# A change to a kernel

A Trainium2 kernel in raw Bass for eight cores. Each change is traced through the code before it is run; then its result is given, and at the end why.

## The inputs

From the reference program:

~~~python
D_MODEL = 1024
BATCH = 4
SEQ = 4096
DEPTH = 1
CHUNK = 64
SSM_INNER = 1024
SSM_HEAD_DIM = 64
SSM_HEADS = SSM_INNER // SSM_HEAD_DIM
SSM_GROUPS = 2
SSM_STATE = 128
SSM_CONV = 4
SSM_CONV_DIM = SSM_INNER + 2 * SSM_GROUPS * SSM_STATE
LRU_WIDTH = 1024
LRU_BLOCKS = 16
LRU_BLOCK = LRU_WIDTH // LRU_BLOCKS
LRU_CONV = 4
LRU_C = 8.0
FFN_DIM = 3072
FFN_CONV = 3
N_BRANCHES = 2
RMS_EPS = 1e-6
IN_SPLITS = (
    SSM_INNER,
    SSM_INNER + SSM_CONV_DIM,
    SSM_INNER + SSM_CONV_DIM + SSM_HEADS,
    SSM_INNER + SSM_CONV_DIM + SSM_HEADS + LRU_WIDTH,
    SSM_INNER + SSM_CONV_DIM + SSM_HEADS + 2 * LRU_WIDTH,
)
N_IN = SSM_INNER + SSM_CONV_DIM + SSM_HEADS + 2 * LRU_WIDTH + N_BRANCHES * D_MODEL
def setup_inputs(seed: int = 0) -> dict:
    key = jax.random.key(seed)
    ks = jax.random.split(key, 32)
    L = DEPTH
    f32 = jnp.float32
    def nrm(k, shape, scale):
        return jax.random.normal(k, shape, f32) * scale
    def gain(k, shape):
        return 1.0 + 0.05 * jax.random.normal(k, shape, f32)
    dt0 = jnp.exp(jax.random.uniform(ks[8], (L, SSM_HEADS), f32, np.log(1e-3), np.log(1e-1)))
    a_c = jax.random.uniform(ks[16], (L, LRU_WIDTH), f32, 0.9, 0.999)
    a0 = a_c ** (1.0 / LRU_C)
    return {
        "x": nrm(ks[0], (BATCH, SEQ, D_MODEL), 1.0),
        "mix_pre_norm": gain(ks[1], (L, D_MODEL)),
        "mix_post_norm": gain(ks[2], (L, D_MODEL)),
        "w_in": nrm(ks[3], (L, D_MODEL, N_IN), D_MODEL ** -0.5),
        "ssm_conv_w": nrm(ks[4], (L, SSM_CONV, SSM_CONV_DIM), SSM_CONV ** -0.5),
        "ssm_conv_b": nrm(ks[5], (L, SSM_CONV_DIM), 0.02),
        "ssm_dt_bias": dt0 + jnp.log(-jnp.expm1(-dt0)),
        "ssm_a_log": jnp.log(jax.random.uniform(ks[6], (L, SSM_HEADS), f32, 1.0, 16.0)),
        "ssm_d": 1.0 + 0.1 * jax.random.normal(ks[7], (L, SSM_HEADS), f32),
        "ssm_norm": gain(ks[9], (L, SSM_INNER)),
        "w_proj_ssm": nrm(ks[10], (L, SSM_INNER, D_MODEL), SSM_INNER ** -0.5),
        "lru_conv_w": nrm(ks[11], (L, LRU_CONV, LRU_WIDTH), LRU_CONV ** -0.5),
        "lru_conv_b": nrm(ks[12], (L, LRU_WIDTH), 0.02),
        "lru_wr": nrm(ks[13], (L, LRU_BLOCKS, LRU_BLOCK, LRU_BLOCK), LRU_BLOCK ** -0.5),
        "lru_br": nrm(ks[14], (L, LRU_BLOCKS, LRU_BLOCK), 0.02),
        "lru_wi": nrm(ks[15], (L, LRU_BLOCKS, LRU_BLOCK, LRU_BLOCK), LRU_BLOCK ** -0.5),
        "lru_bi": nrm(ks[17], (L, LRU_BLOCKS, LRU_BLOCK), 0.02),
        "lru_lambda": jnp.log(a0) - jnp.log1p(-a0),
        "w_proj_lru": nrm(ks[18], (L, LRU_WIDTH, D_MODEL), LRU_WIDTH ** -0.5),
        "gate_b": nrm(ks[19], (L, N_BRANCHES, D_MODEL), 0.02),
        "w_out": nrm(ks[20], (L, D_MODEL, D_MODEL), D_MODEL ** -0.5),
        "ffn_pre_norm": gain(ks[21], (L, D_MODEL)),
        "ffn_post_norm": gain(ks[22], (L, D_MODEL)),
        "w_ffn_up": nrm(ks[23], (L, D_MODEL, 2 * FFN_DIM), D_MODEL ** -0.5),
        "ffn_conv_w": nrm(ks[24], (L, FFN_CONV, 2 * FFN_DIM), FFN_CONV ** -0.5),
        "ffn_conv_b": nrm(ks[25], (L, 2 * FFN_DIM), 0.02),
        "w_ffn_down": nrm(ks[26], (L, FFN_DIM, D_MODEL), FFN_DIM ** -0.5),
    }
~~~

## The kernel

This version passes the check below. Parts that the changes do not touch are left out, as marked.

~~~python
import contextlib
import numpy as np
import ml_dtypes
import concourse.bass as bass
import concourse.mybir as mybir
from concourse.bass_utils import run_bass_kernel_spmd
F32 = mybir.dt.float32
BF16 = mybir.dt.bfloat16
AF = mybir.ActivationFunctionType
ALU = mybir.AluOpType
D = 1024
NIN = 6672
FF = 3072
T = 512
NJ = T // 128
EPS = 1e-6
NSLOT = 4
O_CWS, O_CBS, O_CWL, O_CBL, O_BR, O_BI, O_LAM, O_GB, O_CWF, O_CBF, NCV = 0, 48, 60, 92, 100, 108, 116, 124, 140, 284, 332
R_PN1, R_PN2, R_SN, R_W1, R_W2, R_DTB, R_ALOG, R_D, NRB = 0, 1024, 2048, 3072, 4096, 5120, 5136, 5152, 5168
C_A, C_C4, C_C8, C_SP, C_HB, C_HG, C_LNH, C_EPS, C_EPS4, C_A8, NCST = 0, 16, 24, 32, 40, 56, 72, 73, 74, 75, 203
Q_N1, R_N1, Q_N2, R_N2, Q_O, R_O, Q_G, R_G, Q_D, S_D, R_DN, NST = 0, 4, 8, 13, 18, 23, 28, 36, 44, 52, 56, 60
HALO = 4
MODES = ["S", "S", "S", "H", "F", "F", "F", "F"]
XB_PAIRS = [(8, 9), (10, 11), (0, 1), (2, 3), (4, 5), (6, 7)]
XB_LAST = 6
# ... lines 26 to 51 left out
    def up(self, sem, *event, by=1):
        self.n[sem] = self.n.get(sem, 0) + by
        self.at[event] = (sem, self.n[sem])
        return self.sems.get(sem), by
    def same(self, event, as_event):
        self.at[event] = self.at[as_event]
    def on(self, *event):
        if self.known is None:
            return None, 0
        sem, value = self.known[event]
        return self.sems[sem], value
# ... lines 63 to 69 left out
        self.do = engine
        self.past = {}
    def wait_ge(self, sem, value):
        if sem is None or self.past.get(id(sem), 0) >= value:
            return
        self.past[id(sem)] = value
        self.do.wait_ge(sem, value)
# ... lines 77 to 83 left out
def build_program():
# ... lines 85 to 87 left out
    F0 = MODES.index("F")
# ... lines 89 to 99 left out
    d_ident = nc.dram_tensor("ident", [128, 288], BF16, kind="ExternalInput").ap()
# ... lines 101 to 105 left out
    def sb(name, shape, dtype):
        return es.enter_context(nc.sbuf_tensor("s_" + name, list(shape), dtype))
    cvec = sb("cvec", [128, NCV], F32)
    rowb = sb("rowb", [128, NRB], F32)
    consts = sb("ident", [128, 288], BF16)
    ident = consts[:, 0:128]
# ... lines 112 to 118 left out
    cst = sb("cst", [128, NCST], F32)
# ... lines 120 to 124 left out
    lru_h = sb("lru_h", [128, 8], F32)
# ... lines 126 to 147 left out
    xsT = [regA[:, 4096 + c * T:4096 + (c + 1) * T] for c in range(8)]
    mergedT = regA[:, 4096:8192].rearrange("p (c t) -> p c t", t=T)
    xs_tok = [regA[:, 8192 + j * 1024:8192 + (j + 1) * 1024] for j in range(NJ)]
    fT = regA[:, :].rearrange("p (c t) -> p c t", t=T)
    regB = sb("regB", [128, 8 * T], BF16)
    y_bT = regB[:, :].rearrange("p (c t) -> p c t", t=T)
# ... lines 154 to 160 stand in the diff
    dtv = sb("dtv", [128, 4, 16], F32)
    dec = sb("dec", [128, 4, 16], F32)
    exb = sb("exb", [128, 3, 4, 16], F32)
    exps = [sb(f"exps{i}", [128, 4, 128], F32) for i in range(4)]
# ... lines 165 to 178 left out
    bank = [pair[i // 2][:, i % 2, :] for i in range(8)]
    bankb = [b.bitcast(BF16) for b in bank]
    resident = {g: slots[g[1]] if g[0] == "xb" else slots[3] if g[1] == 0 else y_aT for g in RESIDENT}
    tally = Tally()
    up, on = tally.up, tally.on
    where = {}
# ... lines 185 to 192 left out
        return y_bT if ti in (1, 3) else hT
    def x_of(n, ti, j):
        return two(j) if n == 1 and ti > F0 else x_tok[j][:]
    def xb_acc(ti, u):
        i = [u in p for p in XB_PAIRS].index(True)
        if ti < F0:
            return spare[i % 3][:, (u % 2) * T:(u % 2 + 1) * T]
        return gen[:, 2 * (i % 4) + u % 2, :]
    def xb_pr(ti, i):
        if ti == 0:
            return (i + 2) % 4
        return 3 - i % 2 if ti < F0 else i % 4
    def xcf(ch):
# ... lines 206 to 213 stand in the diff
        if m < 4:
            return x_tok[m][:, k * T:(k + 1) * T]
        return gen[:, {4: 6, 5: 8, 6: 0, 7: 4}[m] + k, :]
    def f_acc(c, k):
        return gen[:, 4 + 2 * (c % 4) + k, :]
    def two_of(j):
        return gen[0:2, 8:10, :] if j == HALO else gen[:, 2 * j:2 * j + 2, :]
    def rows_of(j):
        return slice(0, 2) if j == HALO else slice(0, 128)
    def x_halo():
        return gen[0:2, 10:12, :]
# ... lines 225 to 262 left out
    def pe_program(pe):
        frees = {}
        def take(b, at, *freed):
            for event in frees.get(b, ()):
                pe.wait_ge(*on(*event))
            frees[b] = freed
            where[at] = b
            return bank[b]
# ... lines 271 to 290 left out
        def dt_in(ti, b):
            take(b, ("dt", ti), ("dt_b", ti))
            pe.wait_ge(*on("nm_c", 1, ti, NJ - 1))
            pe.wait_ge(*on("wdt"))
            for j in range(NJ):
                for kc in range(8):
                    mm = pe.do.matmul(bank[b][:, j * 16:(j + 1) * 16], hT_of(ti)[:, kc, j * 128:(j + 1) * 128], wdt[:, kc, :],
                                      start=(kc == 0), stop=(kc == 7))
            mm.then_inc(*up("p_norm", "dt", ti))
        def decays(ti, b):
# ... lines 301 to 312 left out
        def sums(ti, b):
            take(b, ("at", ti), ("at_r", ti))
            pe.wait_ge(*on("dt_a", ti))
            js = full_chunks(ti)
            for j in js:
                mm = pe.do.matmul(bank[b][:, j * 128:(j + 1) * 128], adt8[:, j, :], U, start=True, stop=True)
            mm.then_inc(*up("p_norm", "at", ti))
        def xb_pair(ti, i, w):
            u0, u1 = XB_PAIRS[i]
            for u in (u0, u1):
                b = 2 * xb_pr(ti, i) + u % 2
                take(b, ("xb", ti, u), ("xb_free", ti, u0))
                if MODES[ti] == "S" and u0 == 10:
# ... lines 326 to 329 left out
        def lx_pair(ti, p, w, pr):
            for ch in (2 * p, 2 * p + 1):
                b = 2 * pr + ch % 2
                take(b, ("lx", ti, ch), ("lx_free", ti, 2 * p))
# ... lines 334 to 340 stand in the diff
            pe.wait_ge(*on("xcb", ti, ch))
            pe.do.matmul(bank[2 * pr], bd[:, ch, :], xcb[ch % 2][:], start=True, stop=True)
            pe.do.matmul(bank[2 * pr + 1], bd[:, 8 + ch, :], xcb[ch % 2][:], start=True, stop=True).then_inc(*up("p_lru", "ri", ti, ch))
        def ly_pair(ti, p, w, pr):
            for ch in (2 * p, 2 * p + 1):
                b = 2 * pr + ch % 2
                take(b, ("ly", ti, ch), ("ly_g", ti, ch))
                fm(bank[b], w, (ch % 4) * 128, hT_of(ti), slice(0, T)).then_inc(*up("p_in", "ly", ti, ch))
        def z_chunk(ti, j, h, k, w, b):
            take(b, ("z", ti, j, h), ("z_s", ti, j, h))
# ... lines 351 to 354 left out
        def to_tokens(ti, j, b):
            take(b, ("xst", ti, j), ("xs_c", ti, j))
            pe.wait_ge(*on("xb_fn", ti, XB_LAST + 1))
            for c in range(8):
                mm = pe.do.transpose(bankb[b][:, c * 128:(c + 1) * 128], xsT[c][:, j * 128:(j + 1) * 128], ident)
            mm.then_inc(*up("p_ssd", "xst", ti, j))
            take(b + 1, ("bt", ti, j), ("b_c", ti, j))
            for g in range(2):
                mm = pe.do.transpose(bankb[b + 1][:, g * 128:(g + 1) * 128], BT[g][:, j * 128:(j + 1) * 128], ident)
            mm.then_inc(*up("p_ssd", "bt", ti, j))
# ... lines 365 to 370 left out
        def front(ti, j):
# ... lines 372 to 387 left out
        def state_in(ti, s):
# ... lines 389 to 451 left out
        def xb_kept(ti, i):
            if ti < F0:
                pe.wait_ge(*on("nm_c", 1, ti, NJ - 1))
                xb_pair(ti, i, kept("xb", XB_PAIRS[i][0] // 4))
        def lx_kept(ti, p):
            lx_pair(ti, p, kept("lx", p // 2), 0)
        def narrow(ti, kind, n_cols, per, *srcs):
            b = ssd_bank((kind + "2", ti), (kind + "2_r", ti))
            for g in range(n_cols // 4):
                k, w = weights(ti, kind, g)
                for c in range(4):
# ... lines 463 to 465 left out
                        co = 256 * half + (c % 2) * 128
                    else:
                        col, act2, co = 4 * g + c, srcs[0], c * 128
                    for kc in range(8):
# ... lines 470 to 515 stand in the diff
            narrow(ti, "mg", 16, 2, last, last)
        def last_rows(ti):
            y_T(ti, 3)
            pe.wait_ge(*on("yT_c", ti, 3))
            pe.wait_ge(*on("y_b2", ti))
            narrow(ti, "mp", 16, 2, y_a2, y_b2)
        def own_tile(ti):
            if ti == F0:
                dt_in(ti, 6)
            for h in (2, 0, 1):
                if ti == F0 and h == 0:
                    decays(ti, 7)
# ... lines 528 to 599 left out
            for c in range(24):
# ... lines 601 to 603 left out
                for k, w in ((0, gw), (1, vw)):
                    if ti == F0:
                        pr = (2 * c + k) % 4
# ... lines 607 to 619 left out
            for h in range(2):
                for kb in range(3):
                    k, w = weights(ti, "dn", h, kb)
                    pe.wait_ge(*on("ff_f", ti, kb * 8 + 7))
                    for i, j in enumerate(DOWN_J):
# ... lines 625 to 633 left out
                        if h == 1 and ti + 1 < NT:
                            if kb == 0:
                                norm_T(1, ti + 1, i, i)
                            if kb == 1 and i == 3:
                                dt_in(ti + 1, 0)
                            if kb == 2 and i == 2:
                                decays(ti + 1, 1)
                    tally.same(("w_free", k), ("dn", ti, h, kb, j))
        for j in range(NJ):
            norm_T(1, 0, j, 4 + j)
        dt_in(0, 2)
        decays(0, 3)
        for i in range(6):
# ... lines 647 to 652 stand in the diff
                own_tile(ti)
            else:
                prefix_tile(ti, mode)
    def act_program(act):
        def ACT(out, in_, func, **kw):
            return act.do.activation(out=out, in_=in_, func=func, **kw)
        def square(in_, n, col, sem, event, over=None, rows=slice(0, 128)):
            act.wait_ge(*on(*junk_by[0]))
            out = junk[rows, 0:n] if len(in_.shape) == 2 else junk[rows, :].rearrange("p (a t) -> p a t", a=2)
            ACT(out, in_, AF.Square, scale=(over or n) ** -0.5, accum_out=stat[rows, col:col + 1]).then_inc(*up(sem, *event))
            junk_by[0] = event
        def rstd(q, r, n, eps, sem, *event, rows=slice(0, 128)):
            ACT(stat[rows, r:r + n], stat[rows, q:q + n], AF.Ln, bias=cst[rows, eps:eps + 1]).then_inc(*up(sem, "ln_" + event[0], *event[1:]))
            act.wait_ge(*on("ln_" + event[0], *event[1:]))
            ACT(stat[rows, r:r + n], stat[rows, r:r + n], AF.Exp, scale=-0.5).then_inc(*up(sem, *event))
        def norm_r(n, ti, js):
            act.wait_ge(*on("nm_q", n, ti, js[-1]))
            q, r = (Q_N1, R_N1) if n == 1 else (Q_N2, R_N2)
            rstd(q + js[0], r + js[0], len(js), C_EPS, "a_norm", "nm_r", n, ti, js[-1], rows=rows_of(js[0]))
            for j in js[:-1]:
                tally.same(("nm_r", n, ti, j), ("nm_r", n, ti, js[-1]))
        def norm_in(n, ti, j):
            if n == 1:
                act.wait_ge(*on("x_in", ti, j))
            else:
                act.wait_ge(*on("wo_x", ti, j))
            square(two_of(j) if j == HALO else x_of(n, ti, j), D, (Q_N1 if n == 1 else Q_N2) + j, "a_norm", ("nm_q", n, ti, j), rows=rows_of(j))
        def norm_out(n, ti, j):
            act.wait_ge(*on("nm_t", n, ti, j))
            if j == HALO:
                ACT(hTw[:, :, 0:2], bankb[where["nm", n, ti, j]][:, 0:16].rearrange("p (c t) -> p c t", t=2), AF.Identity,
                    scale=flag[:, 0:1]).then_inc(*up("a_norm", "nm_c", n, ti, j))
                return
            ACT((hT_of(ti) if n == 1 else hT)[:, :, j * 128:(j + 1) * 128], bankb[where["nm", n, ti, j]].rearrange("p (c t) -> p c t", t=128),
                AF.Copy).then_inc(*up("a_norm", "nm_c", n, ti, j))
# ... lines 688 to 692 left out
        def decays_out(ti):
            act.wait_ge(*on("cs", ti))
            if ti > 0:
                act.wait_ge(*on("st_m", ti - 1, len(segments(ti - 1)) - 1))
            e = exb[:, :, :, :].rearrange("p a j e -> p (a j e)")
            ps = bank[where["cs", ti]]
            n = 128 + 16 * len(segments(ti))
            ACT(e[:, 0:n], ps[:, 0:n], AF.Exp).then_inc(*up("a_norm", "cs_e", ti))
        def xb_in(ti, i):
# ... lines 702 to 709 left out
            for u in (u0, u1):
                ACT(xb_acc(ti, u), pair[xb_pr(ti, i)][:, u % 2, :], AF.Identity, scale=cvec[:, O_CWS + u * 4 + 3:O_CWS + u * 4 + 4],
                    bias=cvec[:, O_CBS + u:O_CBS + u + 1])
            ACT(halo_s[:, u0:u0 + 2, :], pair[xb_pr(ti, i)][:, :, T - 3:T], AF.Copy).then_inc(*up("a_in", "xb_in", ti, u0))
        def xb_out(ti, i):
            u0, u1 = XB_PAIRS[i]
            if MODES[ti] == "S" and u0 == 10:
                tally.same(("xb_fn", ti, u1), ("xb_free", ti, u0))
                return
            if 0 < ti <= F0:
                act.wait_ge(*on("bt", ti - 1, 3))
            for u in (u0, u1):
                act.wait_ge(*on("xb_tap", ti, u, 2))
                dst = xsT[u] if u < 8 else BT[u - 8][:] if u < 10 else CT[u - 10][:]
                ACT(dst, xb_acc(ti, u), AF.Silu).then_inc(*up("a_in", "xb_fn", ti, u))
        def xs_out(ti, j):
            act.wait_ge(*on("xst", ti, j))
            ACT(xs_tok[j], bankb[where["xst", ti, j]], AF.Copy).then_inc(*up("a_ssd", "xs_c", ti, j))
        def z_out(ti, j, h):
            act.wait_ge(*on("z", ti, j, h))
            ACT(siluz[j][:, h * 512:(h + 1) * 512], bank[where["z", ti, j, h]], AF.Silu).then_inc(*up("a_in", "z_s", ti, j, h))
        def lx_in(ti, p):
            b = where["lx", ti, 2 * p]
            act.wait_ge(*on("lx", ti, 2 * p))
            act.wait_ge(*on("hc_l", ti))
            act.wait_ge(*on(*lx_gens(ti, p)))
            if p >= 2 and MODES[ti] == "F":
                act.wait_ge(*on("lx_yb", ti, 2 * p - 3))
            for ch in (2 * p, 2 * p + 1):
                ACT(xcf(ch), bank[b + ch % 2], AF.Identity, scale=cvec[:, O_CWL + ch * 4 + 3:O_CWL + ch * 4 + 4],
                    bias=cvec[:, O_CBL + ch:O_CBL + ch + 1])
            ACT(halo_l[:, 2 * p:2 * p + 2, :], pair[b // 2][:, :, T - 3:T], AF.Copy).then_inc(*up("a_lru", "lx_in", ti, 2 * p))
        def lx_cast(ti, p):
            for ch in (2 * p, 2 * p + 1):
                act.wait_ge(*on("lx_tap", ti, ch, 2))
# ... lines 745 to 766 stand in the diff
                ACT(lru_r(ch), lru_r(ch), AF.Exp, scale=cst[:, C_C8 + ch:C_C8 + ch + 1], bias=cst[:, C_C8 + ch:C_C8 + ch + 1]).then_inc(*up("a_lru", "lx_m0", ti, ch))
            for ch in both:
                act.wait_ge(*on("lx_m0", ti, ch))
                ACT(lru_r(ch), lru_r(ch), AF.Ln, scale=-1.0, bias=1.0).then_inc(*up("a_lru", "lx_m1", ti, ch))
            for ch in both:
                act.wait_ge(*on("lx_m1", ti, ch))
                ACT(lru_r(ch), lru_r(ch), AF.Exp, scale=0.5, bias=cst[:, C_LNH:C_LNH + 1]).then_inc(*up("a_lru", "lx_m", ti, ch))
        def ly_out(ti, p):
            for ch in (2 * p, 2 * p + 1):
                act.wait_ge(*on("ly", ti, ch))
                ACT(y_bT[:, ch, :], bank[where["ly", ti, ch]], AF.Gelu_apprx_tanh).then_inc(*up("a_in", "ly_g", ti, ch))
# ... lines 778 to 790 left out
        def seg_exps(ti, j):
            for q in range(4):
                act.wait_ge(*on("sg", ti, j, q))
                act.wait_ge(*on(*exps_by[q]))
                ACT(exps[q][:, :, :], bank[where["sg", ti, j, q]].rearrange("p (e l) -> p e l", l=128),
                    AF.Exp).then_inc(*up("a_ssd", "sg_e", ti, j, q))
                exps_by[q] = ("MT", ti, j, q)
        def state_out(ti, s):
            act.wait_ge(*on("st_a", ti, s, 1))
            js = segments(ti)[s]
            if full(ti, js[-1]):
                act.wait_ge(*on("yo", ti, js[-1], 1))
            ACT(ssm_state_bf[:], ssm_state[:], AF.Copy).then_inc(*up("a_ssd", "st_b", ti, s))
# ... lines 804 to 826 left out
        def narrow_out(ti, kind):
            if kind == "ly":
                act.wait_ge(*on("ly2", ti, 1))
                ACT(ly2[:, :, :], bank[where["ly2", ti]][:, 0:16].rearrange("p (c t) -> p c t", t=2),
                    AF.Gelu_apprx_tanh).then_inc(*up("a_mix", "ly2_r", ti))
            else:
                act.wait_ge(*on("mg2_r", ti))
                ACT(gate2[:, :, :, :], gate2[:, :, :, :], AF.Tanh, scale=0.5).then_inc(*up("a_mix", "mg2_t", ti))
        def next_xb_in(ti, i):
            if ti < F0:
                xb_in(ti, i)
# ... lines 838 to 895 stand in the diff
            i_f = ti - F0
            if i_f == 0:
                dt_out(ti)
            for i in range(6):
# ... lines 900 to 905 left out
                if i_f == 0 and i == 1:
                    decays_out(ti)
# ... lines 908 to 952 left out
            for c in range(25):
                if c < 24:
# ... lines 955 to 962 left out
                    for k in range(2):
                        o = (k * 24 + c) * 3
                        src = f_ps(ti, c, k)[:, :, 2:258] if i_f == 0 else f_ps(ti, c, k)
                        ACT(halves(ti, f_acc(c, k)), src, AF.Identity, scale=cvec[:, O_CWF + o + 2:O_CWF + o + 3],
                            bias=cvec[:, O_CBF + k * 24 + c:O_CBF + k * 24 + c + 1])
# ... lines 968 to 996 left out
        for j in range(NJ):
            norm_in(1, 0, j)
        norm_r(1, 0, range(NJ))
        act.wait_ge(*on("const"))
        ACT(cst[:, C_A:C_A + 16], rowb[:, R_ALOG:R_ALOG + 16], AF.Exp).then_inc(*up("a_const", "alog"))
        ACT(cst[:, C_SP:C_SP + 8], cvec[:, O_LAM:O_LAM + 8], AF.Exp, scale=-1.0).then_inc(*up("a_const", "lam0"))
        act.wait_ge(*on("lam0"))
        ACT(cst[:, C_SP:C_SP + 8], cst[:, C_SP:C_SP + 8], AF.Ln, bias=1.0).then_inc(*up("a_const", "lam"))
        for j in range(NJ):
            norm_out(1, 0, j)
        dt_out(0)
        decays_out(0)
# ... lines 1009 to 1018 stand in the diff
            if mode == "F":
                own_tile(ti)
            else:
                prefix_tile(ti, mode)
    def dve_program(dve):
        def TT(out, a, b, op):
            return dve.do.tensor_tensor(out=out, in0=a, in1=b, op=op)
        def STT(out, a, s, b, op0, op1):
            return dve.do.scalar_tensor_tensor(out=out, in0=a, scalar=s, in1=b, op0=op0, op1=op1)
        def norm_h(n, ti, j):
# ... lines 1029 to 1033 left out
            STT(h_tok[j % 2][rows_of(j), :], x, stat[rows_of(j), r:r + 1], rowb[rows_of(j), w:w + D], ALU.mult, ALU.mult).then_inc(*up("v_norm", "nm_h", n, ti, j))
            h_by[j % 2] = ("nm_t", n, ti, j)
        def norm_out(ti, j):
            dve.wait_ge(*on("nm_t", 1, ti, j))
            dve.do.tensor_copy(out=hT[:, :, j * 128:(j + 1) * 128],
                               in_=bankb[where["nm", 1, ti, j]].rearrange("p (c t) -> p c t", t=128)).then_inc(*up("v_norm", "nm_c", 1, ti, j))
        def dt_bias(ti):
# ... lines 1041 to 1045 left out
            TT(dtv[:, :, :], bank[where["dt", ti]][:, 0:64].rearrange("p (j e) -> p j e", e=16),
               rowb[:, R_DTB:R_DTB + 16].unsqueeze(1).broadcast_to([128, 4, 16]), ALU.add).then_inc(*up("v_norm", "dt_b", ti))
# ... lines 1048 to 1059 left out
        def split(ti):
# ... lines 1061 to 1066 left out
            TT(left[64:128, js], ps[64:128, js], acsT[64:128, js], ALU.subtract).then_inc(*up("v_norm", "at_r", ti))
# ... lines 1068 to 1070 left out
            TT(acsT[96:128, js], left[96:128, js], acsT[96:128, js], ALU.subtract).then_inc(*up("v_norm", "at_l", ti))
            split_by[0] = ("MT", ti, NJ - 1, 3)
        def decays(ti):
            dve.wait_ge(*on("cs_e", ti))
            TT(dec[:, :, :], dtv[:, :, :], exb[:, 1, :, :], ALU.mult).then_inc(*up("v_norm", "dec", ti))
        def conv(st, ti, u0, acc, hc, woff, sem):
            both = (u0, u0 + 1)
            dve.wait_ge(*on(st + "_in", ti, u0))
            for u in both:
                TT(acc(u)[:, 0:3], acc(u)[:, 0:3], hc[:, u, :], ALU.add).then_inc(*up(sem, st + "_pre", ti, u))
            for k in range(3):
                for u in both:
# ... lines 1083 to 1086 left out
                    STT(acc(u)[:, 3 - k:T], bank[where[st, ti, u]][:, 0:T - 3 + k], cvec[:, woff + u * 4 + k:woff + u * 4 + k + 1],
                        acc(u)[:, 3 - k:T], ALU.mult, ALU.add).then_inc(*up(sem, st + "_tap", ti, u, k))
            tally.same((st + "_free", ti, u0), (st + "_tap", ti, u0 + 1, 2))
        def xb_conv(ti, i):
            u0 = XB_PAIRS[i][0]
            if not (MODES[ti] == "S" and u0 == 10):
                conv("xb", ti, u0, lambda u: xb_acc(ti, u), hc_s, O_CWS, "v_in")
        def lx_conv(ti, p):
# ... lines 1095 to 1101 stand in the diff
            dst = xs_tok[j]
            if full(ti, j):
                dst = xs_dec[:, :]
                dve.wait_ge(*on(*xs_dec_by[0]))
                xs_dec_by[0] = ("st", ti, segments(ti).index((j,)), 1)
            TT(heads(dst), heads(xs_tok[j]), per_head(dec[:, j, :], 16), ALU.mult).then_inc(*up("v_ssd", "xs_dec", ti, j))
        def state(ti, s):
            dve.wait_ge(*on(*state_by[0]))
            TT(heads(ssm_state[:, :]), heads(ssm_state[:, :]), per_head(exb[:, 2, s, :], 16), ALU.mult).then_inc(*up("v_ssd", "st_m", ti, s))
            dve.wait_ge(*on("st_m", ti, s))
            for g in range(2):
                gs = slice(g * 512, (g + 1) * 512)
                dve.wait_ge(*on("st", ti, s, g))
                TT(ssm_state[:, gs], ssm_state[:, gs], bank[where["st", ti, s, g]], ALU.add).then_inc(*up("v_ssd", "st_a", ti, s, g))
            state_by[0] = ("st_a", ti, s, 1)
            if MODES[ti] != "S" and (ti, s) != (NT - 1, NJ - 1):
                state_by[0] = ("st_b", ti, s) if (MODES[ti], s) != ("H", 1) else ("st_a", ti, s, 1)
        def lru_ix(ti, p):
# ... lines 1120 to 1131 stand in the diff
                if ti > 0:
# ... lines 1133 to 1139 stand in the diff
                dve.wait_ge(*on("lx_sc", ti, ch))
                dve.wait_ge(*on("ly_g", ti, ch))
                TT(y_bT[:, ch, :], xcf(ch), y_bT[:, ch, :], ALU.mult).then_inc(*up("v_lru", "lx_yb", ti, ch))
        def mask(ti, j):
            dve.wait_ge(*on("cb", ti, j))
            TT(cbTm[j % 2][:, :, :], bank[where["cb", ti, j]][:, 0:256].rearrange("p (g l) -> p g l", l=128),
               U.unsqueeze(1).broadcast_to([128, 2, 128]), ALU.mult).then_inc(*up("v_ssd", "cb_m", ti, j))
        def mix_weights(ti, j):
            dve.wait_ge(*on("cb_m", ti, j))
            dve.wait_ge(*on(*MT_by[j % 2]))
            MT_by[j % 2] = ("yd", ti, j, 1)
            for q in range(4):
                dve.wait_ge(*on("sg_e", ti, j, q))
                TT(MT[j % 2][:, q * 4:(q + 1) * 4, :], exps[q][:, :, :],
                   cbTm[j % 2][:, q // 2, :].unsqueeze(1).broadcast_to([128, 4, 128]), ALU.mult).then_inc(*up("v_ssd", "MT", ti, j, q))
        def y_scale(ti, j):
            dve.wait_ge(*on(*ybuf_by[0]))
            for g in range(2):
                gs = slice(g * 512, (g + 1) * 512)
                dve.wait_ge(*on("yo", ti, j, g))
                TT(heads(ybuf[:, gs]), heads(bank[where["yo", ti, j, g]]), per_head(exb[:, 0, j, g * 8:(g + 1) * 8], 8),
                   ALU.mult).then_inc(*up("v_ssd", "yo_m", ti, j, g))
        def y_sum(ti, j):
            for g in range(2):
# ... lines 1164 to 1166 left out
                TT(ybuf[:, gs], ybuf[:, gs], bank[where["yd", ti, j, g]], ALU.add).then_inc(*up("v_ssd", "yd_a", ti, j, g))
# ... lines 1168 to 1194 left out
        def wo_x(ti, j):
# ... lines 1196 to 1199 left out
            if j == HALO:
                STT(two_of(j), two_of(j), r, x_halo(), ALU.mult, ALU.add).then_inc(*up("v_mix", "wo_x", ti, j))
            else:
                STT(x_tok[j][:], two(j), r, x_tok[j][:], ALU.mult, ALU.add).then_inc(*up("v_mix", "wo_x", ti, j))
        def next_xb_conv(ti, i):
            if ti < F0:
                xb_conv(ti, i)
        def mg2_bias(ti):
            dve.wait_ge(*on("mg2", ti, 3))
            TT(gate2[:, :, :, :], bank[where["mg2", ti]][:, 0:32].rearrange("p (k m t) -> p k m t", k=2, m=8),
               cvec[:, O_GB:O_GB + 16].rearrange("p (k m) -> p k m", k=2).unsqueeze(3).broadcast_to([128, 2, 8, 2]),
               ALU.add).then_inc(*up("v_mix", "mg2_r", ti))
        def lru_y2(ti):
            dve.wait_ge(*on("lx_hc", ti, 7))
            dve.wait_ge(*on("ly2_r", ti))
            TT(y_b2[:, :, :], lru2[:, :, :], ly2[:, :, :], ALU.mult).then_inc(*up("v_lru", "y_b2", ti))
        def merge2(ti):
            dve.wait_ge(*on("mp2", ti, 3))
            dve.wait_ge(*on("mg2_t", ti))
            STT(gate2[:, :, :, :], gate2[:, :, :, :], 1.0, bank[where["mp2", ti]][:, 0:32].rearrange("p (k m t) -> p k m t", k=2, m=8),
                ALU.add, ALU.mult).then_inc(*up("v_mix", "mp2_r", ti))
            dve.wait_ge(*on("mp2_r", ti))
            TT(merged2[:, :, :], gate2[:, 0, :, :], gate2[:, 1, :, :], ALU.add).then_inc(*up("v_mix", "merged2", ti))
        def flagged(ti):
            dve.wait_ge(*on("st_a", ti, 1, 1))
            dve.wait_ge(*on("lx_hc", ti, 7))
# ... lines 1226 to 1282 stand in the diff
            lru_y2(ti)
            mg2_bias(ti)
        def own_tile(ti):
            if ti == F0:
                dt_bias(ti)
                dt_a(ti)
            for i in range(6):
                xb_conv(ti, i)
                if ti == F0 and i == 0:
                    decays(ti)
            if ti == F0:
# ... lines 1294 to 1368 left out
            for j in DOWN_J:
                dve.wait_ge(*on("dn_w", ti, 1, j))
                for h, dw in ((0, dw0[j]), (1, dw1(j))):
                    xs = x_tok[j][:, h * 512:(h + 1) * 512]
                    STT(xs, dw, stat[:, R_DN + j:R_DN + j + 1], xs, ALU.mult, ALU.add).then_inc(*up("v_ffn", "out", ti, j))
# ... lines 1374 to 1382 left out
        dve.do.tensor_scalar(out=cst[:, C_HB:C_HB + 16], in0=cvec[:, O_BR:O_BR + 16], scalar1=0.5, scalar2=None, op0=ALU.mult).then_inc(*up("v_const", "c_hb"))
        dve.do.tensor_scalar(out=cst[:, C_HG:C_HG + 16], in0=cvec[:, O_GB:O_GB + 16], scalar1=0.5, scalar2=None, op0=ALU.mult).then_inc(*up("v_const", "c_hg"))
        dve.wait_ge(*on("alog"))
        dve.do.tensor_scalar(out=cst[:, C_A:C_A + 16], in0=cst[:, C_A:C_A + 16], scalar1=-1.0, scalar2=None, op0=ALU.mult).then_inc(*up("v_const", "c_a"))
        dve.wait_ge(*on("c_a"))
        dve.wait_ge(*on("ready"))
        for k in (0, 4, 6):
            dve.do.tensor_copy(out=cst[:, C_A8 + 16 * k:C_A8 + 16 * k + 16], in_=cst[:, C_A:C_A + 16]).then_inc(*up("v_const", "c_a8"))
        dve.wait_ge(*on("lam"))
        dve.do.tensor_scalar(out=cst[:, C_C4:C_C4 + 8], in0=cst[:, C_SP:C_SP + 8], scalar1=-4.0, scalar2=None, op0=ALU.mult).then_inc(*up("v_const", "c_4"))
        dve.do.tensor_scalar(out=cst[:, C_C8:C_C8 + 8], in0=cst[:, C_SP:C_SP + 8], scalar1=-8.0, scalar2=None, op0=ALU.mult).then_inc(*up("v_const", "cst"))
        dve.wait_ge(*on("cst"))
        dve.wait_ge(*on("ready"))
        for j in range(NJ):
            norm_h(1, 0, j)
# ... lines 1398 to 1404 stand in the diff
                dve.do.tensor_copy(out=bd[:, :, :], in_=bdf).then_inc(*up("v_const", "bd"))
        lx_conv(0, 0)
        for ti, mode in enumerate(MODES):
            if mode == "F":
                own_tile(ti)
            else:
                prefix_tile(ti, mode)
    def pool_program(pool):
# ... lines 1413 to 1421 left out
        def TT(out, a, b, op):
            return pool.do.tensor_tensor(out=out, in0=a, in1=b, op=op)
        def before_tile(name, ti, halo, hc, n, woff, *saved):
# ... lines 1425 to 1431 left out
            TT(hc_t[:, 1, 0:n, 0:1], halo[:, :, 2:3], tap(2, 1), ALU.mult).then_inc(*up("g_in", name + "0", ti))
            pool.wait_ge(*on(name + "0", ti))
            TT(hc[:, :, 0:2], hc[:, :, 0:2], hc_t[:, 0, 0:n, 0:2], ALU.add).then_inc(*up("g_in", name + "1", ti))
# ... lines 1435 to 1445 left out
        def mults(ti, j):
            pool.wait_ge(*on("xs_c", ti, j))
            pool.wait_ge(*on(*xsD_by[0]))
            TT(heads(xsD[:, :]), heads(xs_tok[j]), per_head(rowb[:, R_D:R_D + 16], 16), ALU.mult).then_inc(*up("g_ssd", "xsD", ti, j))
            pool.wait_ge(*on(*mult_by[j % 2]))
            TT(heads(xdt[j % 2][:, :]), heads(xs_tok[j]), per_head(dtv[:, j, :], 16), ALU.mult).then_inc(*up("g_ssd", "xdt", ti, j))
            mult_by[j % 2] = ("yd", ti, j, 1)
            xsD_by[0] = ("yd", ti, j, 1)
# ... lines 1454 to 1460 left out
        def edges(ti):
# ... lines 1462 to 1465 left out
            bias = cvec[:, O_CBF:O_CBF + 48].rearrange("p (g c k) -> p c g k", g=2, k=1).broadcast_to([128, 24, 2, 2])
# ... lines 1467 to 1477 left out
            TT(fT[:, :, 0:2], edge_t[:, 0, :, 0, :], edge_t[:, 0, :, 1, :], ALU.mult).then_inc(*up("g_ffn", "ff_fix", ti))
        w_view = dram["w_in"].rearrange("(kc p) c -> p kc c", p=128)
        pool.do.dma_start(out=wdt[:, :, :], in_=w_view[:, :, 2560:2576]).then_inc(*up("d_wdt", "wdt", by=16))
# ... lines 1481 to 1493 left out
        pool.do.memset(cst[:, C_A8:C_A8 + 128], 0.0).then_inc(*up("g_const", "zero0"))
        pool.do.memset(cst[:, C_EPS:C_EPS + 1], EPS).then_inc(*up("g_const", "zero0"))
        pool.do.memset(cst[:, C_EPS4:C_EPS4 + 1], 4.0 * EPS).then_inc(*up("g_const", "zero0"))
        pool.do.memset(cst[:, C_LNH:C_LNH + 1], float(np.log(0.5))).then_inc(*up("g_const", "ready"))
# ... lines 1498 to 1502 left out
        before_l(0)
        convert(8)
        for ti, mode in enumerate(MODES):
            if mode != "F":
                if mode == "S":
                    before_s(ti + 1)
                else:
                    mults(ti, 3)
                    convert(len(todo))
                lru_keep(ti, 0)
                lru_keep(ti, 1)
                lru_keep(ti, 2)
                if mode == "S":
                    before_l(ti + 1)
                    convert(8)
                lru_keep(ti, 3)
                if mode == "H":
                    before_s(ti + 1)
                    before_l(ti + 1)
                continue
            mults(ti, 0)
            for r in range(4):
                if r < 3:
                    mults(ti, r + 1)
# ... lines 1527 to 1544 left out
        sp.do.dma_start(out=rowb[:], in_=d_rowb).then_inc(*up("d_const", "const", by=16))
        sp.do.dma_start(out=bdf, in_=d_bd).then_inc(*up("d_bd", "bd_in", by=16))
        for ti in range(F0):
# ... lines 1548 to 1557 left out
        for k, (ti, g) in enumerate(plan):
# ... lines 1559 to 1605 left out
def prep_shared(inp):
# ... lines 1607 to 1618 left out
        for ch in range(8):
# ... lines 1620 to 1654 left out
    ident = np.zeros((128, 288), f)
# ... lines 1656 to 1669 left out
def kernel(**inputs):
    x = np.asarray(inputs["x"], dtype=np.float32)
    B, S, _ = x.shape
# ... lines 1673 to 1689 left out
~~~

## The check

Each version is built for the chip and then run in the instruction-level simulator with its race detector on. The run must end, and the outputs must be finite and agree with the reference within bounds. A version can fail by a data race, a semaphore race, a deadlock, NaN or inf, wrong values, a read of memory that it has not written, or a refusal by the build. The simulator fills memory that was never written with NaN and refuses most reads of bytes that still belong to an earlier tile.

## Change 1, to the kernel above

~~~diff
--- before.py
+++ after.py
@@ -154,7 +154,8 @@
     dw0 = [regB[:, :].bitcast(F32)[:, j * 512:(j + 1) * 512] for j in range(NJ)]
     BT = [sb(f"BT{g}", [128, T], BF16) for g in range(2)]
     CT = [sb(f"CT{g}", [128, T], BF16) for g in range(2)]
-    B_tok = [sb(f"B_tok{j}", [128, 256], BF16) for j in range(NJ)]
+    B_all = sb("B_tok", [128, NJ, 256], BF16)
+    B_tok = [B_all[:, j, :] for j in range(NJ)]
     y_aT = sb("y_aT", [128, 8, T], BF16)
     gen = sb("gen", [128, 12, T], F32)
     xcb = [sb(f"xcb{i}", [128, T], BF16) for i in range(2)]
@@ -206,8 +207,8 @@
         return gen[:, 8 + 2 * ((ch // 2) % 2) + ch % 2, :]
     def lru_r(ch):
         return gen[:, ch % 2, :]
-    def lru_i(ch):
-        return gen[:, 2 + ch % 2, :]
+    def lru_i(ti, ch):
+        return gen[:, (6 if ti < F0 and ch % 4 > 1 else 2) + ch % 2, :]
     def lru_a(ch):
         return gen[:, 4 + ch % 2, :]
     def gate(ti, m, k):
@@ -334,7 +335,7 @@
                 mm = fm(bank[b], w, (ch % 4) * 128, hT_of(ti), slice(0, T))
             mm.then_inc(*up("p_in", "lx", ti, 2 * p))
         def ri(ti, ch):
-            pr = 1 - ch % 2
+            pr = 1 if ti < F0 else 1 - ch % 2
             take(2 * pr, ("ri", ti, ch), ("lx_t", ti, ch))
             take(2 * pr + 1, ("ri1", ti, ch), ("lx_t", ti, ch))
             pe.wait_ge(*on("bd"))
@@ -470,46 +471,64 @@
                         mm = pe.do.matmul(bank[b][:, col * 2:col * 2 + 2], w[:, kc, co:co + 128], act2[:, kc, :], start=(kc == 0), stop=(kc == 7))
                 mm.then_inc(*up("p_mix", kind + "2", ti, g))
                 tally.same(("w_free", k), (kind + "2", ti, g))
+        def lx_ahead(ti, p):
+            if p < 2:
+                lx_kept(ti, p + 2)
+            elif ti + 1 < F0:
+                lx_kept(ti + 1, p - 2)
+        def B_T(ti, b):
+            take(b, ("bt", ti, 3), ("b_c", ti, 3))
+            pe.wait_ge(*on("xb_fn", ti, 9))
+            for j in range(NJ):
+                for g in range(2):
+                    mm = pe.do.transpose(bankb[b][:, j * 256 + g * 128:j * 256 + g * 128 + 128], BT[g][:, j * 128:(j + 1) * 128], ident)
+            mm.then_inc(*up("p_ssd", "bt", ti, 3))
+        def xs_T(ti, j, b):
+            take(b, ("xst", ti, j), ("xs_c", ti, j))
+            pe.wait_ge(*on("xb_fn", ti, XB_LAST + 1))
+            for c in range(8):
+                mm = pe.do.transpose(bankb[b][:, c * 128:(c + 1) * 128], xsT[c][:, j * 128:(j + 1) * 128], ident)
+            mm.then_inc(*up("p_ssd", "xst", ti, j))
         def prefix_tile(ti, mode):
             nx = ti + 1
-            lx_kept(ti, 1)
-            for j in range(NJ):
-                to_tokens(ti, j, 4 + 2 * (j % 2))
+            lx_ahead(ti, 0)
+            ri(ti, 2)
+            ri(ti, 3)
             for j in range(NJ):
                 norm_T(1, nx, j, 4 + j)
-            ri(ti, 2)
-            ri(ti, 3)
-            state_in(ti, 0)
+            B_T(ti, 4)
+            for j in range(NJ):
+                xs_T(ti, j, (5, 6, 7, 4)[j])
             xb_kept(nx, 0)
-            lx_kept(ti, 2)
+            lx_ahead(ti, 1)
             if mode == "S":
-                dt_in(nx, 2)
-            else:
+                dt_in(nx, 5)
+            ri(ti, 4)
+            xb_kept(nx, 1)
+            if mode == "H":
                 for h in range(2):
                     k, w = weights(ti, "z", h)
                     z_chunk(ti, 3, h, k, w, 6 + h)
-                sums(ti, 2)
-            xb_kept(nx, 1)
-            ri(ti, 4)
+                sums(ti, 5)
             ri(ti, 5)
+            state_in(ti, 0)
             xb_kept(nx, 2)
-            lx_kept(ti, 3)
-            if mode == "S":
-                decays(nx, 3)
-            else:
-                front(ti, 3)
+            lx_ahead(ti, 2)
+            ri(ti, 6)
+            xb_kept(nx, 3)
+            if mode == "H":
                 last = hT_of(ti)[:, :, T - 2:T]
                 narrow(ti, "ly", 8, 1, last)
-            xb_kept(nx, 3)
-            ri(ti, 6)
             ri(ti, 7)
             xb_kept(nx, 4)
             if mode == "S":
-                lx_kept(nx, 0)
+                decays(nx, 4)
+                lx_ahead(ti, 3)
+                ri(nx, 0)
                 xb_kept(nx, 5)
-                ri(nx, 0)
                 ri(nx, 1)
                 return
+            front(ti, 3)
             y_off(ti, 3)
             y_diag(ti, 3)
             state_in(ti, 1)
@@ -647,6 +666,7 @@
             xb_kept(0, i)
         lx_kept(0, 0)
         ri(0, 0)
+        lx_kept(0, 1)
         ri(0, 1)
         for ti, mode in enumerate(MODES):
             if mode == "F":
@@ -745,22 +765,29 @@
                 if p > 0 or ti > 0:
                     act.wait_ge(*on("ri", ti, ch - 2) if p > 0 else on("ri", ti - 1, ch + 6))
                 ACT(xcb[ch % 2][:], xcf(ch), AF.Copy).then_inc(*up("a_lru", "xcb", ti, ch))
+        def lru_gate(ti, ch):
+            p = ch // 2
+            b = where["ri", ti, ch]
+            act.wait_ge(*on("ri", ti, ch))
+            if p > 0:
+                act.wait_ge(*on("lx_b" if ti < F0 else "lx_sc", ti, ch - 2))
+            elif MODES[ti] == "F":
+                act.wait_ge(*on("xb_fn", ti, XB_LAST + 1))
+            elif ti > 0:
+                act.wait_ge(*on("lx_b", ti - 1, ch + 6))
+            ACT(lru_r(ch), bank[b], AF.Tanh, scale=0.5, bias=cst[:, C_HB + ch:C_HB + ch + 1]).then_inc(*up("a_lru", "lx_r", ti, ch))
+            ACT(lru_i(ti, ch), bank[b + 1], AF.Tanh, scale=0.5, bias=cst[:, C_HB + 8 + ch:C_HB + 9 + ch]).then_inc(*up("a_lru", "lx_t", ti, ch))
         def lru_gates(ti, p):
-            for ch in (2 * p, 2 * p + 1):
-                b = where["ri", ti, ch]
-                act.wait_ge(*on("ri", ti, ch))
-                if p > 0:
-                    act.wait_ge(*on("lx_sc", ti, ch - 2))
-                elif MODES[ti] == "F":
-                    act.wait_ge(*on("xb_fn", ti, XB_LAST + 1))
-                elif ti > 0:
-                    act.wait_ge(*on("lx_sc", ti - 1, ch + 6))
-                ACT(lru_r(ch), bank[b], AF.Tanh, scale=0.5, bias=cst[:, C_HB + ch:C_HB + ch + 1]).then_inc(*up("a_lru", "lx_r", ti, ch))
-                ACT(lru_i(ch), bank[b + 1], AF.Tanh, scale=0.5, bias=cst[:, C_HB + 8 + ch:C_HB + 9 + ch]).then_inc(*up("a_lru", "lx_t", ti, ch))
+            lru_gate(ti, 2 * p)
+            lru_gate(ti, 2 * p + 1)
         def lru_exps(ti, p):
             both = (2 * p, 2 * p + 1)
             for ch in both:
                 act.wait_ge(*on("lx_r", ti, ch))
+                if p > 0:
+                    act.wait_ge(*on("lx_sc", ti, ch - 2))
+                elif 0 < ti < F0:
+                    act.wait_ge(*on("lx_sc", ti - 1, ch + 6))
                 ACT(lru_a(ch), lru_r(ch), AF.Exp, scale=cst[:, C_C4 + ch:C_C4 + ch + 1], bias=cst[:, C_C4 + ch:C_C4 + ch + 1]).then_inc(*up("a_lru", "lx_a", ti, ch))
             for ch in both:
                 act.wait_ge(*on("lx_a", ti, ch))
@@ -838,58 +865,67 @@
         def next_xb_out(ti, i):
             if ti < F0:
                 xb_out(ti, i)
+        def lx_next(ti, p):
+            if p < 3:
+                lx_in(ti, p + 1)
+            elif ti + 1 < F0:
+                lx_in(ti + 1, 0)
         def prefix_tile(ti, mode):
             nx = ti + 1
+            lx_next(ti, 0)
             lru_exps(ti, 0)
-            lx_in(ti, 1)
-            for j in range(NJ):
-                norm_in(1, nx, j)
-            norm_r(1, nx, range(NJ))
+            lx_cast(ti, 1)
+            xb_out(ti, 4)
+            xb_out(ti, 5)
+            lru_gate(ti, 2)
+            norm_out(1, nx, 0)
+            lru_gate(ti, 3)
+            norm_out(1, nx, 1)
+            lx_next(ti, 1)
+            norm_out(1, nx, 2)
+            norm_out(1, nx, 3)
+            lru_exps(ti, 1)
+            next_xb_in(nx, 0)
             for j in range(NJ):
                 xs_out(ti, j)
-            lx_cast(ti, 1)
-            for j in range(NJ):
-                norm_out(1, nx, j)
-            lru_gates(ti, 1)
-            next_xb_in(nx, 0)
-            lru_exps(ti, 1)
-            lx_in(ti, 2)
+            lx_cast(ti, 2)
+            lru_gate(ti, 4)
             next_xb_in(nx, 1)
-            if mode == "H":
-                state_out(ti, 0)
-            lx_cast(ti, 2)
             if mode == "H":
                 z_out(ti, 3, 0)
                 z_out(ti, 3, 1)
-            next_xb_out(nx, 0)
-            lru_gates(ti, 2)
-            next_xb_in(nx, 2)
+            lru_gate(ti, 5)
+            lx_next(ti, 2)
             lru_exps(ti, 2)
             if mode == "S":
                 dt_out(nx)
-            lx_in(ti, 3)
+            next_xb_in(nx, 2)
+            lx_cast(ti, 3)
+            next_xb_out(nx, 0)
+            next_xb_out(nx, 1)
+            lru_gate(ti, 6)
             next_xb_in(nx, 3)
-            if mode == "S":
-                decays_out(nx)
-            else:
-                seg_exps(ti, 3)
-            lx_cast(ti, 3)
-            next_xb_out(nx, 1)
-            next_xb_out(nx, 2)
             if mode == "H":
+                state_out(ti, 0)
                 narrow_out(ti, "ly")
-            lru_gates(ti, 3)
-            next_xb_in(nx, 4)
+            lru_gate(ti, 7)
+            lx_next(ti, 3)
             lru_exps(ti, 3)
             if mode == "S":
-                lx_in(nx, 0)
+                next_xb_in(nx, 4)
+                if nx + 1 <= F0:
+                    for j in range(NJ):
+                        norm_in(1, nx + 1, j)
+                    norm_r(1, nx + 1, range(NJ))
+                decays_out(nx)
+                lx_cast(nx, 0)
+                xb_out(nx, 2)
+                xb_out(nx, 3)
+                lru_gate(nx, 0)
                 xb_in(nx, 5)
-                lx_cast(nx, 0)
-                xb_out(nx, 3)
-                xb_out(nx, 4)
-                lru_gates(nx, 0)
-                xb_out(nx, 5)
+                lru_gate(nx, 1)
                 return
+            seg_exps(ti, 3)
             y_square(ti, 3)
             y_r(ti, 3)
         def own_tile(ti):
@@ -1009,10 +1045,12 @@
         act.wait_ge(*on("cst"))
         for i in range(6):
             xb_in(0, i)
-            if i > 0:
+            if 0 < i < 5:
                 xb_out(0, i - 1)
         lx_in(0, 0)
-        xb_out(0, 5)
+        for j in range(NJ):
+            norm_in(1, 1, j)
+        norm_r(1, 1, range(NJ))
         lx_cast(0, 0)
         lru_gates(0, 0)
         for ti, mode in enumerate(MODES):
@@ -1095,7 +1133,7 @@
             conv("lx", ti, 2 * p, xcf, hc_l, O_CWL, "v_lru")
         def b_out(ti, j):
             dve.wait_ge(*on("bt", ti, j))
-            dve.do.tensor_copy(out=B_tok[j][:], in_=bankb[where["xst", ti, j] + 1][:, 0:256]).then_inc(*up("v_ssd", "b_c", ti, j))
+            dve.do.tensor_copy(out=B_tok[j], in_=bankb[where["xst", ti, j] + 1][:, 0:256]).then_inc(*up("v_ssd", "b_c", ti, j))
         def xs_decay(ti, j):
             dve.wait_ge(*on("dec", ti))
             dve.wait_ge(*on("xs_c", ti, j))
@@ -1120,12 +1158,12 @@
             for ch in (2 * p, 2 * p + 1):
                 dve.wait_ge(*on("lx_t", ti, ch))
                 dve.wait_ge(*on("xcb", ti, ch))
-                STT(lru_i(ch), lru_i(ch), 1.0, xcf(ch), ALU.add, ALU.mult).then_inc(*up("v_lru", "lx_ix", ti, ch))
+                STT(lru_i(ti, ch), lru_i(ti, ch), 1.0, xcf(ch), ALU.add, ALU.mult).then_inc(*up("v_lru", "lx_ix", ti, ch))
         def lru_b(ti, p):
             for ch in (2 * p, 2 * p + 1):
                 dve.wait_ge(*on("lx_m", ti, ch))
                 dve.wait_ge(*on("lx_ix", ti, ch))
-                TT(lru_i(ch), lru_i(ch), lru_r(ch), ALU.mult).then_inc(*up("v_lru", "lx_b", ti, ch))
+                TT(lru_i(ti, ch), lru_i(ti, ch), lru_r(ch), ALU.mult).then_inc(*up("v_lru", "lx_b", ti, ch))
         def lru_scan(ti, p):
             for ch in (2 * p, 2 * p + 1):
                 dve.wait_ge(*on("lx_b", ti, ch))
@@ -1133,7 +1171,7 @@
                     dve.wait_ge(*on("lx_hc", ti - 1, ch))
                 if MODES[ti] == "F" and ti == F0:
                     dve.wait_ge(*on("flagged"))
-                dve.do.tensor_tensor_scan(out=xcf(ch), data0=lru_a(ch), data1=lru_i(ch), initial=lru_h[:, ch:ch + 1],
+                dve.do.tensor_tensor_scan(out=xcf(ch), data0=lru_a(ch), data1=lru_i(ti, ch), initial=lru_h[:, ch:ch + 1],
                                           op0=ALU.mult, op1=ALU.add).then_inc(*up("v_lru", "lx_sc", ti, ch))
         def lru_y(ti, p):
             for ch in (2 * p, 2 * p + 1):
@@ -1226,57 +1264,59 @@
             for out, t in ((lru_h[:], lru2[:, :, 1]), (halo_s[:, :, :], halo_s[:, :, :]), (halo_l[:, :, :], halo_l[:, :, :]), (ssm_state[:], ssm_state[:])):
                 dve.do.tensor_scalar(out=out, in0=t, scalar1=flag[:, 0:1], scalar2=None, op0=ALU.mult).then_inc(*up("v_ssd", "flagged"))
             dve.wait_ge(*on("flagged"))
+        def B_out(ti):
+            dve.wait_ge(*on("bt", ti, 3))
+            dve.do.tensor_copy(out=B_all[:, :, :].rearrange("p j n -> p (j n)"), in_=bankb[where["bt", ti, 3]]).then_inc(*up("v_ssd", "b_c", ti, 3))
+        def lx_next(ti, p):
+            if p < 3:
+                lx_conv(ti, p + 1)
+            elif ti + 1 < F0:
+                lx_conv(ti + 1, 0)
         def prefix_tile(ti, mode):
             nx = ti + 1
             lru_ix(ti, 0)
-            for j in range(NJ):
-                b_out(ti, j)
+            lx_next(ti, 0)
+            xb_conv(ti, 5)
             lru_b(ti, 0)
-            lx_conv(ti, 1)
             lru_scan(ti, 0)
             for j in range(NJ):
                 norm_h(1, nx, j)
+            lru_ix(ti, 1)
+            lx_next(ti, 1)
+            B_out(ti)
+            lru_b(ti, 1)
+            lru_scan(ti, 1)
+            next_xb_conv(nx, 0)
             for j in range(3):
                 xs_decay(ti, j)
             if mode == "S":
                 xs_decay(ti, 3)
-            lru_ix(ti, 1)
-            next_xb_conv(nx, 0)
-            if mode == "S":
                 dt_bias(nx)
-            lru_b(ti, 1)
-            lx_conv(ti, 2)
-            lru_scan(ti, 1)
+            lru_ix(ti, 2)
+            lx_next(ti, 2)
             state(ti, 0)
             next_xb_conv(nx, 1)
-            if mode == "H":
-                split(ti)
-            lru_ix(ti, 2)
-            next_xb_conv(nx, 2)
             lru_b(ti, 2)
+            lru_scan(ti, 2)
             if mode == "S":
                 dt_a(nx)
-            lx_conv(ti, 3)
-            lru_scan(ti, 2)
+            next_xb_conv(nx, 2)
+            if mode == "H":
+                xs_decay(ti, 3)
+                split(ti)
+            lru_ix(ti, 3)
+            lx_next(ti, 3)
             next_xb_conv(nx, 3)
+            lru_b(ti, 3)
+            lru_scan(ti, 3)
+            next_xb_conv(nx, 4)
             if mode == "S":
                 decays(nx)
-            else:
-                xs_decay(ti, 3)
-                mask(ti, 3)
-                mix_weights(ti, 3)
-            lru_ix(ti, 3)
-            next_xb_conv(nx, 4)
-            if mode == "S":
-                lru_b(ti, 3)
-                lx_conv(nx, 0)
-                lru_scan(ti, 3)
-                xb_conv(nx, 5)
                 return
+            mask(ti, 3)
             y_scale(ti, 3)
+            mix_weights(ti, 3)
             y_sum(ti, 3)
-            lru_b(ti, 3)
-            lru_scan(ti, 3)
             state(ti, 1)
             flagged(ti)
             y_norm(ti, 3)
@@ -1398,7 +1438,7 @@
         dt_bias(0)
         dt_a(0)
         decays(0)
-        for i in range(6):
+        for i in range(5):
             xb_conv(0, i)
             if i == 3:
                 dve.wait_ge(*on("bd_in"))
~~~

### Trace

1. Hunks in order.
- B_tok becomes slices of one tensor `B_all` [128,4,256] BF16, the same bytes.
- `lru_i(ti, ch)`: in prefix tiles ch%4 in {2,3} moves to gen slots 6,7; otherwise slots 2,3.
- `ri`: prefix tiles always use banks 2,3.
- PE: new `lx_ahead`, `B_T`, `xs_T`; `prefix_tile` reordered; `lx_kept(0, 1)` added at the start.
- ACT: `lru_gate` split out and waiting on "lx_b" in prefix tiles; `lru_exps` gains "lx_sc" waits; `prefix_tile` reordered; norms run a tile earlier; `xb_out` calls moved.
- DVE: `B_out`, `lx_next`, a reordered `prefix_tile`, and one fewer initial `xb_conv`.

2. B_all. `B_T` writes bf16 columns j*256+g*128 of one bank: j=0,g=0 at 0, j=1,g=1 at 384, j=3,g=1 at 896..1023. That is 1024 bf16, or 2 KiB, exactly one bank. `B_out` copies [128,1024] onto the `(j n)` view, so the order matches `B_tok[j]`. The Trainium skill (PSUM page) says a PE transpose with 2-byte output overwrites and never accumulates, so eight in one bank are sound. Prefix tiles now record only ("bt", ti, 3) and ("b_c", ti, 3); which j the body of `state_in` names is left out. Shapes close.

3. Do gen slots collide? For ch=0..7 in a prefix tile lru_i uses 2,3,6,7,2,3,6,7. lru_r has 0,1, lru_a 4,5, xcf 8..11, and xb_acc uses `spare` in prefix tiles. `lru_gate(ti, 4)` overwrites slot 2 after lx_b(ti,2). DVE runs scan(ti,0) before `lru_b(ti, 1)`, both on v_lru, so the read of slot 2 is over. lru_r(4), slot 0, was last read by lx_b(ti,2). For ch=0 of tile 1, lx_b(0,6) follows scan(0,2) on DVE, the last reader of slot 2. lru_a is covered by the added `lx_sc` waits. These accesses are ordered.

4. Does `xb_out` overwrite xsT too early? Its wait is `on("bt", ti - 1, 3)`, and B_T now precedes the four xs_T, so that event no longer covers xsT reads. `xb_out(nx, 0)` writes BT only. The first xsT write is `xb_out(nx, 2)` late in the tile, after ACT has run `xs_out(ti, 0..3)`, each waiting on xst(ti,j). The xsT reads are over by then.

5. Norm one tile ahead. The start now norms tile 1; tiles 0,1,2 norm tiles 2,3,4 (`nx + 1 <= F0`). Each of 1..4 is normed once. The wait is on x_in; the loads that raise it are in left-out lines, so their order cannot be checked here. No printed contradiction.

6. PE banks in tile 0, traced in order. `lx_ahead(0, 0)` takes banks 0,1. `ri(0, 2)` and `ri(0, 3)` take 2,3, the second after lx_t(0,2). norm_T(1,1,j) takes 4,5,6,7. `B_T(0, 4)` takes 4 after tile 1's first norm is copied out. `xs_T` with `(5, 6, 7, 4)[j]`: j=0 bank 5, j=1 bank 6, j=2 bank 7, j=3 bank 4. Each call is `take(b, ("xst", ti, j), ("xs_c", ti, j))`, so frees[6] = xs_c(0,1) and frees[7] = xs_c(0,2). Bank 4 for j=3 waits on b_c(0,3).

7. Does PE get through step 6? ACT runs `lx_next(0, 0)`, `lru_exps(0, 0)`, `lx_cast(0, 1)`, `xb_out` 4 and 5, gates 2 and 3, the norm copies and `lx_next(0, 1)`. DVE runs `lru_ix(0, 0)`, `lx_conv(0, 1)`, `xb_conv(0, 5)`, `lru_b(0, 0)`, the scan, the norm_h calls, `lru_ix(0, 1)`, `lx_conv(0, 2)` and `B_out(0)`. Each printed wait is met by something earlier in these orders: gate 2 needs lx_b(0,0), norm_T(1,1,0) needs nm_h(1,1,0), and B_out needs bt(0,3). So all four xs_T issue.

8. The next PE call is `xb_kept(nx, 0)` with nx=1. `xb_pr(1, 0)` returns `3 - i % 2` = 3, so `b = 2 * xb_pr(ti, i) + u % 2` gives bank 6 for u=8 and bank 7 for u=9. `take(6, ...)` waits on xs_c(1's predecessor tile 0, j=1) before any matmul for ("xb",1,8). That event comes only from ACT's `xs_out(0, 1)`.

9. When does ACT issue `xs_out(0, 1)`? The new lines read:
`lru_exps(ti, 1)`
`next_xb_in(nx, 0)`
`for j in range(NJ): xs_out(ti, j)`
Since 1 < F0=4, `next_xb_in(1, 0)` calls `xb_in(1, 0)`, which reads `pair[xb_pr(ti, i)]`, that is pair 3 (banks 6,7), as the product of PE's xb matmuls. Its opening lines 702 to 709 are left out, but no later printed line orders that read after the matmul, so the working kernel's wait on ("xb",1,u) has to stand there. ACT's stream is in order, so it stops there until PE has filled banks 6 and 7.

10. Can PE's wait be met otherwise? xs_c counts on a_ssd. In tile 0 the only a_ssd increments printed for ACT are the xs_out calls themselves; xs_c(0,1) would be the second. None has been issued. The old order had xs_out for all j, the norms and gates before `next_xb_in(nx, 0)`, so the cycle is new. PE waits for xs_c(0,1), ACT waits for xb(1,8), and each sits ahead of the other's producer.

11. Do other engines break it? DVE goes on to `lru_b(0, 1)` and the scan, which need lru_exps(0,1), already issued. It then stops in `next_xb_conv(1, 0)` on xb_in(1,8). Nothing on DVE or Pool produces either event.

12. Later tiles, briefly: bank 4 is reused by `decays(nx, 4)` after xb_conv(nx,3), and `xb_kept(nx, 5)` after cs_e. Both are consistent, but are not reached.

13. Weighing: data ordering closes in steps 3 and 4. The ACT/PE cycle on banks 6 and 7 in the first prefix tile is certain on every schedule, because both streams are in order and the waits are fixed. The forecast is a deadlock in tile 0.

Verdict before the run: it deadlocks (chance of passing: 4 in 100).

### Result

The version deadlocked.

~~~text
DeadlockException: Deadlock detected!
simulate(): machine quiescent with 5 timeline(s) still parked — deadlock:
  Core 0: ACT waits for PE, PE waits for ACT.
  Core 0: ACT is stuck at I-9464 (EventSemaphore, just before kernel.py:678): p_in (Sem101) is 9 and must be >= 10. PE I-404 (Matmult, kernel.py:283) would add 1, but comes 17 instructions after I-387, where PE is stuck; 136 more instructions would add to it.
  Core 0: PE is stuck at I-387 (EventSemaphore, just before kernel.py:283): a_ssd (Sem110) is 0 and must be >= 2. ACT I-9471 (Activation, kernel.py:678) would add 1, but comes 7 instructions after I-9464, where ACT is stuck; 201 more instructions would add to it.
  Core 0: PL is stuck at I-16555 (EventSemaphore, just before kernel.py:1500): v_lru (Sem116) is 36 and must be >= 49. DVE I-12956 (TensorScalarPtr, kernel.py:1065) would add 1, but comes 27 instructions after I-12929, where DVE is stuck; 444 more instructions would add to it.
  Core 0: DVE is stuck at I-12929 (EventSemaphore, just before kernel.py:1063): a_in (Sem108) is 16 and must be >= 17. ACT I-9469 (Activation, kernel.py:678) would add 1, but comes 5 instructions after I-9464, where ACT is stuck; 187 more instructions would add to it.
  Core 0: SP is stuck at I-16966 (EventSemaphore, just before kernel.py:1575): v_norm (Sem114) is 11 and must be >= 15. DVE I-12954 (TensorTensor, kernel.py:1063) would add 1, but comes 25 instructions after I-12929, where DVE is stuck; 93 more instructions would add to it.
~~~

## Trying a fix

Steps 8 to 10: PE's a_ssd 0, needed 2, is bank 6's xs_c(0,1); ACT's p_in 9, needed 10, is xb(1,8). `xs_out` must precede `next_xb_in`. `state(ti, 0)` likely repeats the slip: banks 4, 5 now held by xb(3,10) and `sums(ti, 5)` are freed by later DVE calls.

~~~diff
--- before.py
+++ after.py
@@ -886,7 +886,7 @@
             norm_out(1, nx, 3)
             lru_exps(ti, 1)
-            next_xb_in(nx, 0)
             for j in range(NJ):
                 xs_out(ti, j)
+            next_xb_in(nx, 0)
             lx_cast(ti, 2)
             lru_gate(ti, 4)
@@ -1295,6 +1295,8 @@
             lru_ix(ti, 2)
             lx_next(ti, 2)
+            next_xb_conv(nx, 1)
+            if mode == "H":
+                split(ti)
             state(ti, 0)
-            next_xb_conv(nx, 1)
             lru_b(ti, 2)
             lru_scan(ti, 2)
@@ -1304,5 +1306,4 @@
             if mode == "H":
                 xs_decay(ti, 3)
-                split(ti)
             lru_ix(ti, 3)
             lx_next(ti, 3)
~~~

All four xs_T can issue before xb(1,8), and `B_out` frees bank 4 without ACT's xb_in, so the cycle closes. On PE, xb(nx,10) and `sums` precede `state_in(ti, 0)`, so moving their DVE consumers ahead of `state` adds no circular wait. The banks of `state_in` are left out, and their conflict is likely, not certain. Later tiles, never reached before, may hide a race or another deadlock; a pass is somewhat likelier than not. Chance of passing: 62 in 100.

The patched version deadlocked.

~~~text
DeadlockException: Deadlock detected!
simulate(): machine quiescent with 5 timeline(s) still parked — deadlock:
  Core 0: ACT waits for PL, PL waits for ACT.
  Core 0: ACT is stuck at I-10115 (EventSemaphore, just before kernel.py:678): g_lru (Sem123) is 24 and must be >= 26. PL I-16674 (TensorCopy, kernel.py:1499) would add 1, but comes 4 instructions after I-16670, where PL is stuck; 39 more instructions would add to it.
  Core 0: PL is stuck at I-16670 (EventSemaphore, just before kernel.py:1464): a_ssd (Sem110) is 12 and must be >= 16. ACT I-10142 (Activation, kernel.py:678) would add 1, but comes 27 instructions after I-10115, where ACT is stuck; 189 more instructions would add to it.
[cut]
~~~

### A second try, on top of the first

The first fault is gone: a_ssd 12 is four xs_c in each of tiles 0 to 2. The run does not say whether the `state` move was needed. The new cycle, in H tile 3, was hidden behind it. Pool (PL) needs a_ssd 16, which is xs_c(3,3), in `mults(ti, 3)`. ACT needs g_lru 26; 24 is likely eight from each earlier tile's `lru_keep`, so 26 is `lru_keep(3, 0)`, asked for through `lx_gens` by `lx_next(ti, 1)`, that is `lx_in(3, 2)`. Change 1 put that call before the `xs_out` loop, while Pool runs `mults` before `lru_keep(3, 0)`. The keep must come first; moving it on Pool leaves the change's ACT order alone. S tiles have no `mults` there.

~~~diff
--- before.py
+++ after.py
@@ -1548,8 +1548,8 @@
                 if mode == "S":
                     before_s(ti + 1)
-                else:
+                lru_keep(ti, 0)
+                if mode == "H":
                     mults(ti, 3)
                     convert(len(todo))
-                lru_keep(ti, 0)
                 lru_keep(ti, 1)
                 lru_keep(ti, 2)
~~~

`lru_keep(3, 0)` likely needs only DVE's first scans, which wait for neither `xs_out` nor `mults`. ACT then passes `lx_in(3, 2)` and reaches `xs_out`, which releases `mults`. `lru_keep(3, 1)` still follows `convert`, but ACT asks for it only in `lx_next(ti, 2)`, after `xs_out` and `z_out`. The body of `convert` is left out, and the rest of H and the F tiles are unreached with this order, so a later fault remains possible. Chance of passing: 72 in 100.

The patched version passed the check.

The patched version passes in the simulator and was not run on a chip. The `xs_out` and `lru_keep` moves cure both cycles. The move of `state(ti, 0)` behind `next_xb_conv` and `split` guesses at the unprinted banks of `state_in`; no run tests it alone, so it may be unneeded order. In tile 3, `mults` and `convert` give up starting before `lru_keep(ti, 0)`. The second try's "must" is too strong, since ACT could instead run `lx_next(ti, 1)` after its `xs_out` loop. That move alone would deadlock: `xs_out(ti, 3)` needs `xs_T` in bank 4, which waits for `B_out`, and DVE runs `B_out` behind `lx_next(ti, 1)`, which waits for ACT's `lx_in(ti, 2)`. `B_out` could move ahead of that call on DVE as well.

## Why change 1 failed

Two in-order engines must not each put a wait ahead of what the other awaits. Before the change, ACT ran `xs_out` ahead of both `lx_in(ti, 2)` and `next_xb_in(nx, 0)`. That protected the bank wait of PE, and in tile 3 also Pool's order of `mults` before `lru_keep(ti, 0)`. The change moved both ACT calls ahead of the loop, and these two moves made two cycles, the second hidden by the first. In the second, ACT awaits Pool's g_lru and Pool awaits the token copy, as the message reports. That the g_lru count is the keep releasing a gen slot is inferred, since the bodies of `lx_gens` and `lru_keep` are left out; the pass after moving `lru_keep(ti, 0)` alone agrees with it. The bank wait and the keep's wait remain and are now met.

A chip would hang too (not run): the Trainium skill calls ACT's queue strict FIFO, has MATMULs start and complete in program order, and lists unsatisfiable semaphore waits as a hang cause.

The trace in hindsight. The forecast of a deadlock in tile 0 was right, and steps 8 to 10 decided it; they hold. Step 9 rested on left-out lines of `xb_in`; the message settles that a p_in wait stands there. Step 7's claim that all four `xs_T` issue is borne out by where PE stopped. The trace took up later tiles only briefly and did not set Pool's `mults(ti, 3)` against ACT's new order, so it missed the cycle in tile 3. For step 5, the second run got past the norms of tiles 1 to 3, and the patched version passed with the rest.

To carry over. When calls are reordered on in-order engines, check for each PSUM bank taken by PE that the engine evacuating its previous contents issues that evacuation before it waits for the new ones. Check each buffer released by a third engine, such as Pool, in the same way, and in each kind of tile.
